# A change to a kernel

A Trainium2 kernel in raw Bass. Each change is traced through the code before it is run; then its result is given, and at the end why.

## The inputs

From the reference program:

~~~python
D_MODEL = 1024
BATCH = 1
SEQ = 512
DEPTH = 2
DEC_BATCH = 1
DEC_SEQ = 64
PAST_LEN = 1024
CHUNK = 64
N_PREV_CHUNKS = 8
N_BAND = N_PREV_CHUNKS + 1
BAND_ROWS = N_PREV_CHUNKS * CHUNK
D_MIX = D_MODEL
HEADS_A = 8
HEAD_DIM_A = 64
WIDTH_A = HEADS_A * HEAD_DIM_A
HEADS_R = 4
HEAD_DIM_R = 128
WIDTH_R = HEADS_R * HEAD_DIM_R
N_PROJ = 3 * WIDTH_A + 4 * WIDTH_R
REL_CLIP = 2 * CHUNK
D_FF = -(-8 * D_MODEL // (3 * 256)) * 256
ROPE_BASE = 10000.0
RMS_EPS = 1e-6
GN_EPS = 1e-5
NEG_INF = -1e30
kernel_name = "hybrid_band_attn_retention_stream_step"
_drawn_inputs = setup_inputs
def setup_inputs(seed: int = 0) -> dict:
    key = jax.random.key(seed)
    ks = jax.random.split(key, 16)
    a_rows = min(BAND_ROWS, PAST_LEN)
    nrm = lambda k, shape, s: jax.random.normal(k, shape, jnp.float32) * s
    return {
        "x_prompt": nrm(ks[0], (BATCH, SEQ, D_MODEL), 1.0),
        "x_sample": nrm(ks[1], (DEC_BATCH, DEC_SEQ, D_MODEL), 1.0),
        "cache_a_k": nrm(ks[2], (DEPTH, DEC_BATCH, a_rows, HEADS_A, HEAD_DIM_A), 1.0),
        "cache_a_v": nrm(ks[3], (DEPTH, DEC_BATCH, a_rows, HEADS_A, HEAD_DIM_A), 1.0),
        "state_ret": nrm(ks[4], (DEPTH, DEC_BATCH, HEADS_R, HEAD_DIM_R, HEAD_DIM_R), 0.5),
        "norm_mix": 1.0 + nrm(ks[5], (DEPTH, D_MODEL), 0.02),
        "w_in": nrm(ks[6], (DEPTH, D_MODEL, N_PROJ), D_MODEL ** -0.5),
        "q_norm": 1.0 + nrm(ks[7], (DEPTH, HEAD_DIM_A), 0.02),
        "k_norm": 1.0 + nrm(ks[8], (DEPTH, HEAD_DIM_A), 0.02),
        "rel_table": nrm(ks[9], (DEPTH, HEADS_A, 2 * REL_CLIP + 1), 0.1),
        "ret_norm": 1.0 + nrm(ks[10], (DEPTH, WIDTH_R), 0.02),
        "w_out": nrm(ks[11], (DEPTH, D_MIX, D_MODEL), D_MIX ** -0.5),
        "norm_ffn": 1.0 + nrm(ks[12], (DEPTH, D_MODEL), 0.02),
        "w_gate": nrm(ks[13], (DEPTH, D_MODEL, D_FF), D_MODEL ** -0.5),
        "w_up": nrm(ks[14], (DEPTH, D_MODEL, D_FF), D_MODEL ** -0.5),
        "w_down": nrm(ks[15], (DEPTH, D_FF, D_MODEL), D_FF ** -0.5),
    }
def setup_inputs(seed=0):
    import zlib
    import numpy as np
    out = dict(_drawn_inputs(seed))
    spreads = {}
    factors = {'q_norm': 8.0,
     'k_norm': 2.693,
     'rel_table': 4.834,
     'ret_norm': 4.476,
     'norm_ffn': 2.759,
     'cache_a_k': 8.0,
     'cache_a_v': 8.0}
    for name, (base, spread) in spreads.items():
        noise = np.random.default_rng([zlib.crc32(name.encode()), seed]).standard_normal(out[name].shape)
        drawn = base * np.exp(spread * noise) if base else spread * noise
        out[name] = __import__('jax').numpy.asarray(drawn.astype(out[name].dtype))
    for name, factor in factors.items():
        out[name] = (out[name] * factor).astype(out[name].dtype)
    return out
~~~

## The kernel

This version passes the check below. Parts that the changes do not touch are left out, as marked.

~~~python
import concourse.bass as bass
from concourse import mybir
from contextlib import ExitStack
F32 = mybir.dt.float32
F32R = mybir.dt.float32r
ALU = mybir.AluOpType
ACT = mybir.ActivationFunctionType
P = 128
DEPTH = 2
D = 1024
KD = D // P
SEQ, DEC = 512, 64
TOK = SEQ + DEC
HALF = TOK // 2
QT = SEQ // P
TT = QT + 1
HA, DA = 8, 64
HR, DR = 4, 128
WA, WR = HA * DA, HR * DR
# ... lines 20 to 24 left out
U_IN = (3 * WA + 4 * WR) // P
U_OUT = D // P
U_LAYER = U_IN + U_OUT + GROUPS * U_OUT
# ... lines 28 to 30 left out
RING = 2
STRIP = 5 * P
# ... lines 33 to 60 left out
def build(nc, x_prompt, x_sample, cache_k, cache_v, state_in, norm_mix, w_in, q_norm, k_norm, rel_table,
# ... lines 62 to 64 left out
    with ctx:
        ROW = TOK * 4
        base = (nc.sbuf_base + 31) // 32 * 32
        A_X = base
        A_MIX = A_X + KD * ROW
        A_SH = A_MIX + 2 * KD * ROW
        A_W = A_SH + 2 * KD * ROW + 2 * FT * ROW
        UNIT = FT * P * 4
        A_ATT = A_W + 3 * RING * UNIT
        A_STRIP = A_ATT + 2 * RING * 2 * SEQ * 4
        A_ROPE = A_STRIP + RING * STRIP * 4
        A_MISC = A_ROPE + 2 * ROW
        def place(name, shape, dt, at):
            return nc.alloc_sbuf_tensor_at(name, shape, dt, offset=at)
        nc.alloc_sbuf_tensor("arena", [P, (A_MISC - base) // 4], F32)
        x = place("x", [P, KD, TOK], F32, A_X)
        mix = place("mix", [P, KD, 2, TOK], F32R, A_MIX)
# ... lines 82 to 86 left out
        q_rev = place("q_rev", [P, WA // P, TOK], F32, A_SH + 8 * ROW)
        vt = place("vt", [P, 4, TOK], F32, A_SH + 12 * ROW)
        qk_ret = place("qk_ret", [P, 8, TOK], F32, A_SH + 16 * ROW)
        A_T = A_SH + 24 * ROW
        va = place("va", [P, TT, WA], F32, A_T)
# ... lines 92 to 97 left out
        A_S2 = A_T + 2 * TT * WA * 4
# ... lines 99 to 137 left out
        f_lo = {name: place(f"lo_{name}", [P, KH, P], F32R, A_LO + SLOT * i) for i, name in enumerate(FACTORS)}
        f_hi["A22"] = place("hi_A22", [P, KH, P], F32R, A_PAIR)
        f_lo["A22"] = place("lo_A22", [P, KH, P], F32R, A_PAIR + SLOT)
        w_sum = {name: place(f"sum_{name}", [P, KH * P], F32, at) for name, at in (
            ("S1", A_STRIP), ("S2", A_STRIP + SLOT), ("S3", A_PAIR + 2 * SLOT), ("S4", A_PAIR + 3 * SLOT))}
        p1_f = place("p1_f", [P, RING, HALF], F32, A_ROPE)
        p15_f = place("p15_f", [P, HALF], F32, A_ROPE + 2 * HROW)
        p16_f = place("p16_f", [P, HALF], F32, A_ROPE + 3 * HROW)
# ... lines 146 to 150 left out
        rsin = place("rsin", [P, TOK], F32, A_ROPE + ROW)
# ... lines 152 to 156 left out
        o_tok = place("o_tok", [P, RING, TT, P], F32, A_ATT + RING * 2 * SEQ * 4)
        s_run = place("s_run", [P, RING, QT - 1, DR], F32, A_ATT + RING * 2 * SEQ * 4 + RING * TT * P * 4)
        assert RING * (2 * TOK - P) <= RING * 2 * SEQ and RING * (TT * P + (QT - 1) * DR) <= RING * 2 * SEQ
# ... lines 160 to 165 stand in the diff
        gains = sb("gains", [P, DEPTH, GAINS])
        gain = sb("gain", [P, GAINS])
        root = sb("root", [P, TT])
# ... lines 169 to 179 left out
        def sem(name):
            return ctx.enter_context(nc.semaphore(name))
        raw_loaded = [sem(f"raw_loaded{s}") for s in range(RING)]
        hi_done, lo_done, w_used, evacuated = sem("hi_done"), sem("lo_done"), sem("w_used"), sem("evacuated")
# ... lines 184 to 197 left out
        ret_ready, tok_ps, tok_evac, g_silu = (sem(n) for n in ("ret_ready", "tok_ps", "tok_evac", "g_silu"))
        ka_out, va_out = sem("ka_out"), sem("va_out")
# ... lines 200 to 207 left out
        ot_out, ot_hi, ot_lo = sem("ot_out"), sem("ot_hi"), sem("ot_lo")
# ... lines 209 to 222 left out
            "p1_out", "p15_made", "p16_made", "c11_out", "c12_made", "c21_made", "c22_made", "gate_scaled", "down_scaled"))
        passed = {e.engine: sem(f"passed_{i}") for i, e in enumerate((nc.gpsimd, nc.scalar, nc.vector, nc.tensor, nc.sync))}
# ... lines 225 to 230 stand in the diff
            "mix_gains_in", "mix_gains_ps", "mix_gains_set", "rest_set", "x_sample_in"))
        block = ctx.enter_context(nc.Block())
        ident = cst[:, C_ID:C_ID + P]
        cos, sin = cst[:, C_COS:C_COS + SEQ], cst[:, C_SIN:C_SIN + SEQ]
        def dense(s):
            return ps[:, 2 * s:2 * s + 2, 0:HALF]
# ... lines 237 to 240 left out
        def x_count(l, which):
            return U_LAYER * l + (RING if which == 0 else U_IN + EV)
        def wait_apart(eng, *waits):
            for semaphore, count in waits:
# ... lines 245 to 250 stand in the diff
        OPERAND.update({name: (sums_b, i) for i, name in enumerate(("T2", "T3", "T4"))})
        FIRST_PAIRS = (("A11", "S1", "A12", "S2", "S4", "S3"), ("A11", "S1", "S2", "A12", "S4", "S3"))
        STEPS = ("A11", "A22", "S2", "S1", "A12", "S3", "S4")
        FACTOR_OF = {"A11": "B11", "A12": "B21", "A22": "T4", "S1": "T1", "S2": "T2", "S3": "T3", "S4": "B22"}
        class Pair:
            def __init__(self, i, off, g):
                self.i, self.off, self.g = i, off, g
                self.par, self.first = off % 2, isinstance(i, int) and 2 * i + off == 0
# ... lines 259 to 266 left out
            def at(self, name):
                if self.first:
                    return FIRST_PAIRS[self.g].index(name)
                return self.count(SEVEN, STEPS.index(name) - 1)
            def raw(self):
                return first_raw if self.first and self.g == 0 else pair_raw[self.par]
# ... lines 273 to 278 left out
        PAIRS = HA // 2
# ... lines 280 to 282 left out
        FIRST_HALF = 3 * WA // P
# ... lines 284 to 306 left out
        def _(sp):
            sp.dma_start(cst[:, C_ID:C_ID + P], const[:, C_ID:C_ID + P]).then_inc(ident_in, 16)
            def load(slot, n, src, dst, also=0):
                sp.wait_ge(hi_done, n + 1 + also)
                sp.wait_ge(lo_done, n + 1 + also)
                sp.dma_start(dst[slot][:], src).then_inc(raw_loaded[slot], 16)
            def load_in(l, c, s, also=0):
                load(s, U_LAYER * l + c + s,
                     w_in[l].rearrange("(k p) n -> p k n", p=P)[:, :, bass.ds((c + s) * P, P)], raw_of, also)
            for s in range(KD // 2):
                c = slice(2 * P * s, 2 * P * s + 2 * P)
                sp.dma_start(stage[:, 0:QT, c], x_prompt[0].rearrange("(t p) d -> p t d", p=P)[:, :, c]).then_inc(x_in[s], 16)
                if s == 0:
                    load_in(0, 0, 0, also=1)
            for l in range(DEPTH):
# ... lines 322 to 342 stand in the diff
                with sp.Fori(2, U_OUT // 2) as c2:
                    c = 2 * c2
                    for s in range(2):
                        load_out(c, s)
                for g in range(GROUPS):
# ... lines 348 to 351 left out
                    def load_pair(n, i, w):
                        col = bass.ds((n.count(1, 0) + g * FT) * P, P)
                        sp.dma_start(pair_raw[n.par][:, i].rearrange("p b (k n) -> p (b k) n", n=P),
                                     w[l].rearrange("(k p) n -> p k n", p=P)[:, :, col]).then_inc(pair_loaded[n.par], 16)
                    def load_next(n):
                        old = n.prev().prev()
                        wait_apart(sp, (f_lo_done, made + n.prev().at("A22") + 1))
                        wait_apart(sp, (w_summed, summed + old.count(4, 4)))
                        for i, w in enumerate((w_gate, w_up)):
                            load_pair(n, i, w)
                    if g:
                        wait_apart(sp, (lo_done, before + U_OUT))
                        for i, w in enumerate((w_gate, w_up)):
                            load_pair(Pair(0, 0, g), i, w)
                    if g == 0:
                        wait_apart(sp, (w_used, before + U_OUT))
                    else:
                        wait_apart(sp, (lo_done, before + U_OUT - 1))
# ... lines 370 to 384 left out
                    for s in range(2):
                        wait_apart(sp, (f_lo_done, made + (LAST.at("A22") if s == 0 else G_PROD - 1) + 1))
                        wait_apart(sp, (w_summed, summed + 4 * (FT - 1 + s)))
# ... lines 388 to 392 left out
            for c in range(KD - 1):
                cols = slice(P * c, P * c + P)
                sp.wait_ge(y_copied[0], c + 1)
                sp.dma_start(y_tok[:, :, cols], stage[:, 0:QT, cols]).then_inc(y_out, 16)
                sp.wait_ge(y_copied[1], c + 1)
                sp.dma_start(y_sample[0][:, cols], stage[0:DEC, QT, cols]).then_inc(y_out, 16)
            cols = slice(P * KD - P, P * KD)
            for i, some in enumerate((slice(0, QT - 1), slice(QT - 1, QT))):
                sp.wait_ge(y_copied[0], KD + i)
                sp.dma_start(y_tok[:, some, cols], stage[:, some, cols]).then_inc(y_out, 16)
            sp.wait_ge(y_out, 16 * (2 * KD + 1))
            sp.wait_ge(ka_out, 32 * DEPTH)
            sp.wait_ge(va_out, 32 * DEPTH)
            for s in range(RING):
                sp.wait_ge(st_stored[s], 2 * 16 * HR // RING * DEPTH)
        @block.gpsimd
        def _(pool):
            pool.dma_start(work[0:DEPTH * HA, 2, 0:2 * REL + 1], rel_table.rearrange("l h r -> (l h) r")).then_inc(rel_in, 16)
            at = DEPTH * (KD + WR // P)
            for src in (q_norm, k_norm):
                for half in range(2):
                    pool.dma_start(gain_rows[at:at + DEPTH, DA * half:DA * half + DA], src).then_inc(qk_gains_in, 16)
# ... lines 415 to 420 left out
            for l in range(DEPTH):
                def load_strips(p):
                    if p >= RING:
                        wait_apart(pool, (biased, NA * l + TT * (p - RING + 1)))
                    for hh in range(2):
                        window = lines[bass.ds(l * HA + 2 * p + hh, 1), 0:STRIP]
                        src = bass.AP(tensor=window.tensor, offset=window.offset, ap=[[1, P], [1, STRIP]])
                        pool.dma_start(strips[p % 2][:, hh, :], src).then_inc(strip_loaded[p % 2], 16)
                def mask_strips(p):
                    wait_apart(pool, (strip_loaded[p % 2], 32 * (PAIRS // RING) * l + 32 * (p // RING + 1)))
                    nc.gpsimd.memset(strips[p % 2][CHUNK:P, :, STRIP - CHUNK:STRIP], MASKED).then_inc(strip_masked, 1)
# ... lines 432 to 441 left out
                wait_apart(pool, (w_used, U_LAYER * l + RING + 1))
# ... lines 443 to 455 left out
                wait_apart(pool, (tok_evac, 3 * TT * l + 2 * TT))
# ... lines 457 to 459 left out
                for p in range(RING, PAIRS):
                    load_strips(p)
                    mask_strips(p)
# ... lines 463 to 468 stand in the diff
        @block.scalar
        def _(eng):
            def hi(slot, count, n, dst, src):
                eng.wait_ge(raw_loaded[slot], count)
                eng.wait_ge(w_used, n + 1)
                nc.scalar.activation(dst[slot][:], src[slot][:], ACT.Copy).then_inc(hi_done, 1)
            def norm_in(l, which, dst, k):
                eng.wait_ge(evacuated, x_count(l, which) + k + 1)
                nc.scalar.activation(dst[:, k, 0, :], x[:, k, :], ACT.Copy,
# ... lines 478 to 487 left out
            def tok_copy(l, group, dst, t):
                eng.wait_ge(tok_ps, 3 * TT * l + TT * group + t + 1)
                r = tok_rows(group, t)
                nc.scalar.activation(dst[0:r, t, :], ps[0:r, tok_bank(group, t), :], ACT.Copy).then_inc(tok_evac, 1)
# ... lines 492 to 494 left out
            at = 0
            for src in (norm_ffn, ret_norm):
                n = DEPTH * src.shape[1] // P
                eng.dma_start(gain_rows[at:at + n, :], src.rearrange("l (k p) -> (l k) p", p=P)).then_inc(gains_in, 16)
# ... lines 499 to 501 left out
            for k in range(KD):
                eng.wait_ge(x_ps, k + 1)
                nc.scalar.activation(x[:, k, SEQ:TOK], ps[:, 5 + 2 * (k % 2), 0:DEC], ACT.Copy).then_inc(x_tail, 1)
# ... lines 505 to 513 left out
            for l in range(DEPTH):
                def unit_hi(n):
                    in_hi(l, n)
# ... lines 517 to 535 left out
                nc.scalar.activation(spread_r[:], spread[:], ACT.Copy).then_inc(spread_set, 1)
                eng.wait_ge(qk_inv, l + 1)
                nc.scalar.activation(qk_hi_row[:], qk_col, ACT.Copy).then_inc(qk_hi, 1)
# ... lines 539 to 547 left out
                def cache_keys(p):
                    eng.wait_ge(kct_ps, HA // 2 * l + p + 1)
                    nc.scalar.activation(kc_t[:], ps[:, 7, :], ACT.Copy).then_inc(kct_evac, 1)
                def attn_out(p):
# ... lines 552 to 554 left out
                    nc.scalar.activation(q_rev[:, p, SEQ:TOK], backwards(ps[:, 7, 0:DEC], DEC), ACT.Copy).then_inc(ot_out, 1)
                def probs_out(k):
# ... lines 557 to 560 left out
                    if t < QT:
                        w = P * (t + 1)
                        nc.scalar.activation(pt[:, k % 2, :, 0:w], ps[:, 4:6, 0:w], ACT.Copy).then_inc(pt_out, 1)
                    else:
                        nc.scalar.activation(pt[:, k % 2, 0, :], ps[:, 4, :], ACT.Copy)
                        nc.scalar.activation(pt[0:DEC, k % 2, 1, 0:P], ps[0:DEC, 5, 0:P], ACT.Copy).then_inc(pt_out, 1)
# ... lines 567 to 581 left out
                for k in range(STEPS_A):
# ... lines 583 to 590 left out
                            tok_copy(l, 1, vr, t)
                    if 1 <= k <= NA:
                        probs_out(k - 1)
# ... lines 594 to 602 stand in the diff
                        eng.wait_ge(dec_st_ps, HR * l + h - 1)
                    c = C_KDEC + h
                    nc.scalar.activation(kd_tok[:, h % 2, 0:QT, :], ps[:, 0, :].rearrange("p (t n) -> p t n", t=QT), ACT.Copy,
                                         scale=cst[:, c:c + 1])
                    nc.scalar.activation(kd_tok[:, h % 2, QT, :], ps[:, 1, 0:P], ACT.Copy,
# ... lines 608 to 619 left out
                    eng.wait_ge(bn_done, HR * l + h + 1)
                    nc.scalar.activation(gnr[:], mv[:, :, 1], ACT.Sqrt, bias=cst[:, C_EPS + 1:C_EPS + 2]).then_inc(gn_root, 1)
                def gate_silu_of(h):
# ... lines 623 to 628 stand in the diff
                ret_keys(0)
                eng.wait_ge(ka_out, 32 * l + 32)
# ... lines 631 to 636 stand in the diff
                        group_root(h - 1)
                        group_normalise(h - 1)
                    half_unit(FIRST_R + 2 * h)
# ... lines 640 to 656 stand in the diff
                def operand_last():
                    c = KD - 1
                    eng.wait_ge(gains_set, 1)
                    eng.wait_ge(evacuated, x_count(l, 1) + c + 1)
                    eng.wait_ge(b_lo, (KD + 4) * l + c - 1)
                    nc.scalar.activation(h_f[:, h_row(c), :], x[:, c, :], ACT.Copy, scale=gain[:, KD + c:KD + c + 1]).then_inc(h_set, 1)
                def operand_hi(c):
                    eng.wait_ge(h_set, KD * l + c + 1)
                    if c < KH:
                        nc.scalar.activation(sums_a[:, 0, c, 0, :], h_f[:, h_row(c), 0:HALF], ACT.Copy)
                        last = nc.scalar.activation(sums_a[:, 3, c, 0, :], t_f[:, 0, c, :], ACT.Copy)
                    else:
                        last = nc.scalar.activation(sums_a[:, 1:3, c - KH, 0, :], halves(h_f[:, h_row(c), :]), ACT.Copy)
# ... lines 670 to 675 left out
                def rms_rows(l):
                    eng.wait_ge(rms_bcast, 2 * l + 2)
                    nc.scalar.activation(row_f[:, 0:SEQ], ps[:, 7, :], ACT.Copy)
                    nc.scalar.activation(row_f[:, SEQ:TOK], ps[:, 6, P:P + DEC], ACT.Copy).then_inc(rms_row, 1)
                def sum_hi(t, some, count):
                    eng.wait_ge(t_set, 2 * KH * l + count)
                    nc.scalar.activation(sums_b[:, t, some, 0, :], t_f[:, 1 + t, some, :], ACT.Copy).then_inc(b_hi, 1)
                def factor_hi(g, n, name, free=None):
                    if name[0] == "S":
                        eng.wait_ge(w_summed, group_no(l, g) * (4 * FT) + n.count(4, int(name[1])))
                        src = w_sum[name][:]
                    else:
                        eng.wait_ge(pair_loaded[n.par], pair_count(l, g, n))
                        src = n.raw()[:, int(name[1]) - 1, int(name[2]) - 1]
                    if free:
                        eng.wait_ge(*free)
                    nc.scalar.activation(f_hi[name].rearrange("p k n -> p (k n)"), src, ACT.Copy).then_inc(f_hi_done, 1)
# ... lines 693 to 697 left out
                for c in range(U_OUT):
# ... lines 699 to 702 left out
                    if c == U_OUT - 1:
                        eng.wait_ge(w_used, U_LAYER * l + FIRST_DOWN + RING)
# ... lines 705 to 709 left out
                for g in range(GROUPS):
# ... lines 711 to 713 left out
                    def product_1(n):
                        eng.wait_ge(products, made + n.at("A11") + 1)
                        if not (n.first or n.prev().first):
                            eng.wait_ge(c21_made, nth + n.count(1, -1))
                        nc.scalar.activation(p1_f[:, n.par, :], ps[:, BANK_1, 0:HALF], ACT.Copy).then_inc(p1_out, 1)
                    def corner_11(n):
                        eng.wait_ge(products, made + n.at("A12") + 1)
                        if not n.first:
                            eng.wait_ge(act_f, nth + n.count(1, 0))
                        nc.scalar.activation(work[:, 0, 0:HALF], ps[:, BANK_1, 0:HALF], ACT.Copy).then_inc(c11_out, 1)
# ... lines 724 to 726 left out
                    def act_high(n):
                        wait_apart(eng, (act_f, nth + n.count(1, 1)))
                        nc.scalar.activation(act[:, bass.ds(n.count(1, 0), 1), 0, :].rearrange("p a b -> p (a b)"), work[:, 2, :],
                                             ACT.Copy).then_inc(act_hi, 1)
# ... lines 731 to 735 left out
                    first = Pair(0, 0, g)
# ... lines 737 to 819 left out
        def _(dve):
# ... lines 821 to 880 left out
            at = 0
# ... lines 882 to 888 left out
            for l in range(DEPTH):
# ... lines 890 to 898 left out
                nc.vector.tensor_tensor(halves(qk[:, 2, :]), ps[:, 4:6, 0:HALF], halves(row_f[:]), ALU.mult).then_inc(evacuated, 1)
# ... lines 900 to 918 left out
                def half_unit(i):
                    n, half = FIRST_HALF + i // 2, i % 2
                    c = slice(HALF * half, HALF * half + HALF)
                    bank = ps[:, half_bank(i), 0:HALF]
# ... lines 923 to 927 left out
                    if n < FIRST_HALF + 8:
# ... lines 929 to 933 left out
                        nc.vector.tensor_tensor(vt[H:P, 0, c], bank[0:H, :], rsin[0:H, c], ALU.mult).then_inc(out, 1)
                        dve.wait_ge(*(out, U_LAYER * l + n + EV + 1) if half else (out, UNITS_H * l + n - FIRST_HALF + 1))
                        nc.vector.tensor_tensor(dst, dst, vt[:, 0, c], ALU.add).then_inc(ret_ready, 1)
                    else:
# ... lines 938 to 941 left out
                        nc.vector.tensor_tensor(dst, bank, row_f[:, c], ALU.mult).then_inc(out, 1)
                    if half == 0:
                        unit_lo(n + 1)
                def qk_normalise(i):
# ... lines 946 to 948 left out
                    src = (qk[:, j, 0:SEQ], qk[:, j, SEQ:TOK])
# ... lines 950 to 957 left out
                    nc.vector.scalar_tensor_tensor(dst, src[1], g, ps[:, b + 1, 0:DEC], ALU.mult, ALU.mult).then_inc(qk_normed, 1)
# ... lines 959 to 966 left out
                def decode_queries(p):
# ... lines 968 to 973 left out
                    nc.vector.tensor_copy(qbd[DA:P, p % 2, DA:P], q_rev[DA:P, p, SEQ:TOK]).then_inc(qbd_ready, 1)
                def add_bias(k):
                    p, t = ITEMS_A[k]
                    waits = [(s_ps, NA * l + k + 1)]
                    if t == 0:
                        waits.append((strip_masked, PAIRS * l + p + 1))
# ... lines 980 to 983 left out
                    for hh in range(2):
                        if t < QT:
                            r, w = slice(0, P), P * (t + 1)
                            src, bias, dst = ps[:, 2 + hh, 0:w], strip[:, hh, STRIP - w:STRIP], sc[:, k % 2, hh, 0:w]
                            c = hh
                        else:
                            r = head_rows(hh)
                            src, bias = ps[r, 2:4, 0:HALF], halves(strip[P - DEC:P, hh, 0:TOK])
                            dst = halves(sc_dec[r, k % 2, 0:TOK])
                            c = 0
                        last = nc.vector.tensor_tensor_reduce(out=dst, in0=src, in1=bias, scale=1.0, scalar=3e38, op0=ALU.add,
                                                              op1=ALU.min, accum_out=least[r, k % 2, c:c + 1])
                    last.then_inc(biased, 1)
                def scale_probs(k):
# ... lines 998 to 1003 left out
                        e = sc[:, k % 2, hh, 0:P * (t + 1)] if t < QT else sc_dec[:, k % 2, 0:TOK]
                        last = nc.vector.tensor_scalar(e, e, rsum[:, k % 2, hh:hh + 1], None, ALU.mult)
# ... lines 1006 to 1012 stand in the diff
                    if k - 1 in AT_A:
                        half_unit(PRE + AT_A.index(k - 1))
# ... lines 1015 to 1049 left out
                def group_stats(h):
                    dve.wait_ge(sv_done, HR * l + h + 1)
                    for t in range(TT):
                        last = nc.vector.bn_stats(bn[:, t, :], ret_tile(t))
                    last.then_inc(bn_parts, 1)
                    wait_apart(dve, (bn_parts, HR * l + h + 1))
                    for t in range(TT):
                        last = nc.vector.bn_aggr(mv[:, t, :], bn[:, t, :])
                    last.then_inc(bn_done, 1)
# ... lines 1059 to 1070 left out
                def gated_lo(h):
                    dve.wait_ge(or_hi, HR * l + h + 1)
                    nc.vector.tensor_tensor(mix[:, 4 + h, 1, :], gate[:, h, :], mix[:, 4 + h, 0, :].bitcast(F32), ALU.subtract).then_inc(or_lo, 1)
# ... lines 1074 to 1096 left out
                nc.vector.memset(p_ret[0:DEC, :, SEQ:TOK], 0.0)
                query_decay(0)
                for h in range(HR):
# ... lines 1100 to 1105 stand in the diff
                        gated(h - 1)
                    states(h)
# ... lines 1108 to 1121 stand in the diff
                gated_lo(HR - 1)
                def add_to_x(n, s, c):
                    projected(n)
# ... lines 1125 to 1127 left out
                def operand(c):
# ... lines 1129 to 1131 left out
                    if c < KH:
                        nc.vector.tensor_scalar(h, x[:, c, :], g, None, ALU.mult).then_inc(h_scaled, 1)
                        dve.wait_ge(h_scaled, KH * l + c + 1)
                        nc.vector.tensor_tensor(t_f[:, 0, c, :], h[:, HALF:TOK], h[:, 0:HALF], ALU.subtract).then_inc(h_set, 1)
# ... lines 1136 to 1139 left out
                def operand_sum_2(j):
                    c = KH + j
                    dve.wait_ge(h_set, KD * l + c + 1)
                    nc.vector.tensor_tensor(t_f[:, 1, j, :], h_f[:, h_row(c), HALF:TOK], t_f[:, 0, j, :], ALU.subtract).then_inc(t_set, 1)
                def operand_sums_34(j):
# ... lines 1145 to 1147 left out
                    nc.vector.tensor_tensor(t_f[:, 3, j, :], h[:, 0:HALF], t_f[:, 1, j, :], ALU.subtract).then_inc(t_set, 1)
# ... lines 1149 to 1157 left out
                def sum_lo(t, some, count):
                    dve.wait_ge(b_hi, PARTS * l + KD + count)
                    nc.vector.tensor_tensor(sums_b[:, t, some, 1, :], t_f[:, 1 + t, some, :], sums_b[:, t, some, 0, :].bitcast(F32),
                                            ALU.subtract).then_inc(b_lo, 1)
# ... lines 1162 to 1166 left out
                def weight_sum(g, n, name):
# ... lines 1168 to 1171 left out
                    if not n.first:
                        wait_apart(dve, (f_lo_done, G_PROD * group_no(l, g) + n.prev().at(name) + 1))
                    if which in (2, 4):
                        wait_apart(dve, (w_summed, count + n.count(4, which - 1 if which == 2 else 2)))
                    in0, in1, op = {1: (raw[:, 1, 0], raw[:, 1, 1], ALU.add), 2: (w_sum["S1"][:], raw[:, 0, 0], ALU.subtract),
                                    3: (raw[:, 0, 0], raw[:, 1, 0], ALU.subtract), 4: (raw[:, 0, 1], w_sum["S2"][:], ALU.subtract)}[which]
                    nc.vector.tensor_tensor(w_sum[name][:], in0, in1, op).then_inc(w_summed, 1)
                def factor_lo(g, n, name, index):
                    dve.wait_ge(f_hi_done, G_PROD * group_no(l, g) + index + 1)
                    src = w_sum[name][:] if name[0] == "S" else n.raw()[:, int(name[1]) - 1, int(name[2]) - 1]
                    nc.vector.tensor_tensor(f_lo[name].rearrange("p k n -> p (k n)"), src,
                                            f_hi[name].rearrange("p k n -> p (k n)").bitcast(F32), ALU.subtract).then_inc(f_lo_done, 1)
# ... lines 1184 to 1190 stand in the diff
                        unit_lo(FIRST_OUT + c + 2)
                    if c < U_OUT - 1:
                        operand(c)
# ... lines 1194 to 1217 left out
                for g in range(GROUPS):
                    made = G_PROD * group_no(l, g)
                    nth = FT * group_no(l, g)
                    first = Pair(0, 0, g)
                    LAST = Pair(0, FT - 1, g)
                    def product_done(n, name):
                        dve.wait_ge(products, made + n.at(name) + 1)
                    def ours(semaphore, n, more=1):
                        dve.wait_ge(semaphore, nth + n.count(1, more))
                    def made_15(n):
# ... lines 1228 to 1231 left out
                        nc.vector.tensor_tensor(p15_f[:], ps[:, BANK_5, 0:HALF], p1_f[:, n.par, :], ALU.add).then_inc(p15_made, 1)
                    def made_16(n):
# ... lines 1234 to 1237 left out
                        nc.vector.tensor_tensor(p16_f[:], ps[:, BANK_6[n.par], 0:HALF], p1_f[:, n.par, :], ALU.add).then_inc(p16_made, 1)
                    def corner_12(n):
# ... lines 1240 to 1243 left out
                        nc.vector.tensor_tensor(work[:, 0, HALF:TOK], ps[:, BANK_5, 0:HALF], p16_f[:], ALU.add).then_inc(c12_made, 1)
                    def corner_22(n):
                        product_done(n, "S3")
                        ours(p15_made, n)
                        if not n.first:
                            ours(act_f, n, 0)
                        nc.vector.tensor_tensor(work[:, 1, HALF:TOK], ps[:, BANK_6[n.par], 0:HALF], p15_f[:], ALU.add).then_inc(c22_made, 1)
                    def corner_21(n):
                        dve.wait_ge(products, made + (n.next().at("A22") + 1 if n is not LAST else G_PROD))
                        nc.vector.tensor_tensor(work[:, 1, 0:HALF], ps[:, BANK_6[n.par], 0:HALF], p1_f[:, n.par, :], ALU.add).then_inc(c21_made, 1)
# ... lines 1254 to 1264 left out
                    def act_low(n):
                        ours(act_hi, n)
                        a = act[:, bass.ds(n.count(1, 0), 1), :, :]
                        nc.vector.tensor_tensor(a[:, :, 1, :].rearrange("p a b -> p (a b)"), work[:, 2, :],
                                                a[:, :, 0, :].rearrange("p a b -> p (a b)").bitcast(F32), ALU.subtract).then_inc(act_lo, 1)
# ... lines 1270 to 1283 left out
                    if g:
                        for i in range(1, 5):
                            weight_sum(g, first, f"S{i}")
# ... lines 1287 to 1289 left out
                    made_15(first)
# ... lines 1291 to 1293 left out
                    made_16(first)
                    if g == 0:
                        sum_lo(2, slice(0, KH), 4)
                        rms_invert(l, 1)
# ... lines 1298 to 1308 stand in the diff
                    follow(first, "S3")
                    follow(first, "S4")
                    if g == 0:
                        dve.wait_ge(rms_row, 2 * l + 2)
                    scale_gate(first)
                    def steps(n):
# ... lines 1315 to 1327 left out
                        corner_22(n)
# ... lines 1329 to 1374 left out
                    for c in range(U_OUT):
# ... lines 1376 to 1382 left out
                        if l + 1 < DEPTH:
                            if c == U_OUT - 2:
                                in_lo(l + 1, 0)
                            norm_lo(l + 1, 0, mix, c)
# ... lines 1387 to 1394 left out
        def _(pe):
            PASSES = ((0, 0), (0, 1), (1, 0))
# ... lines 1397 to 1406 stand in the diff
                pe.wait_ge(lo_done, n + RING + 1)
                if bank is None:
                    pe.wait_ge(evacuated, n + EV - 1)
                    bank = 2 * slot
                for k in range(nk):
                    if ready:
                        ready(k)
                    if midway and k == nk // 2:
                        midway()
                    last = passes(bank, slot, k, nk, src)
                last.then_inc(w_used, 1)
# ... lines 1418 to 1430 left out
            def to_tokens(l, group, tiles, some=range(TT)):
                for t in some:
                    before = [u for u in range(t) if tok_bank(group, u) == tok_bank(group, t)]
                    if before:
                        wait_apart(pe, (tok_evac, 3 * TT * l + TT * group + before[-1] + 1))
# ... lines 1436 to 1439 left out
            pe.sem_inc(w_used, RING)
# ... lines 1441 to 1473 left out
            last.then_inc(w_used, 1)
# ... lines 1475 to 1479 left out
            for l in range(DEPTH):
# ... lines 1481 to 1508 left out
                def half_unit(i):
                    n, half = FIRST_HALF + i // 2, i % 2
# ... lines 1511 to 1523 left out
                    last.then_inc(w_used if half else half_ps, 1)
# ... lines 1525 to 1611 left out
                for k in range(STEPS_A):
# ... lines 1613 to 1622 left out
                    if k == 1:
                        pe.wait_ge(tok_evac, 3 * TT * l + 2 * TT)
# ... lines 1625 to 1637 left out
                def ret_scores(h):
                    if h:
                        pe.wait_ge(decayed, HR * l + h)
                        pe.wait_ge(evacuated, U_LAYER * l + U_IN - HR + h + EV)
# ... lines 1642 to 1678 left out
                pe.wait_ge(evacuated, U_LAYER * l + U_IN - HR + EV)
# ... lines 1680 to 1684 left out
                pe.wait_ge(ot_out, PAIRS * l + PAIRS)
                to_tokens(l, 2, vt, range(3, TT))
                ret_scores(0)
                for h in range(HR):
# ... lines 1689 to 1692 left out
                    else:
                        pe.wait_ge(tok_evac, 3 * TT * l + 3 * TT - 1)
                    half_unit(FIRST_R + 2 * h)
                    if h == 0:
                        pe.wait_ge(tok_evac, 3 * TT * l + 3 * TT)
# ... lines 1698 to 1704 left out
                def mixed(k):
                    if k < 4:
                        pe.wait_ge(ot_lo, HA // 2 * l + k + 1)
                    else:
                        pe.wait_ge(or_lo, HR * l + k - 3)
                pe.wait_ge(evacuated, U_LAYER * l + U_IN + EV)
                pe.wait_ge(lo_done, U_LAYER * l + FIRST_OUT + RING + 1)
# ... lines 1712 to 1728 stand in the diff
                        unit(U_LAYER * l + c + (FIRST_OUT + s), s, KD, mix)
                PARTS = KD + 4
                NEEDS = {"A11": KH, "S1": KH, "A12": KD + 1, "S4": KD + 1, "S2": KD + 2, "S3": KD + 3, "A22": KD + 4}
                for g in range(GROUPS):
# ... lines 1733 to 1736 left out
                    def product(n, name, index, bank, start, *waits):
# ... lines 1738 to 1740 left out
                        tile, at = OPERAND[FACTOR_OF[name]]
                        for k in range(KH):
                            for i, (w, part) in enumerate(PASSES):
                                last = nc.tensor.matmul(ps[:, bank, 0:HALF], (f_hi, f_lo)[w][name][:, k, :], tile[:, at, k, part, :],
# ... lines 1745 to 1747 left out
                    def first_product(name, bank, start, *waits):
                        if g == 0:
                            waits += ((b_lo, PARTS * l + NEEDS[name]),)
                        product(Pair(0, 0, g), name, FIRST_PAIRS[g].index(name), bank, start, *waits)
# ... lines 1752 to 1768 left out
                    def steps(n, after_first=False):
                        old, bank = n.prev(), BANK_6[n.par]
# ... lines 1771 to 1773 left out
                        product(n, "S2", n.at("S2"), bank, True, *waits)
# ... lines 1775 to 1838 left out
def tables():
    import numpy as np
    half = DR // 2
# ... lines 1842 to 1893 left out
~~~

## The check

Each version is built for the chip and then run in the instruction-level simulator with its race detector on. The run must end, and the outputs must be finite and agree with the reference within bounds. A version can fail by a data race, a semaphore race, a deadlock, NaN or inf, wrong values, a read of memory that it has not written, or a refusal by the build. The simulator fills memory that was never written with NaN and refuses most reads of bytes that still belong to an earlier tile.

## Change 1, to the kernel above

~~~diff
--- before.py
+++ after.py
@@ -160,6 +160,8 @@
         sc_dec = sc.rearrange("p r a b -> p r (a b)")
         strip_odd = place("strip_odd", [P, 2, STRIP], F32, A_STRIP)
         strips = (strip_even, strip_odd)
+        att = [place(f"att{p}", [P, 2, TOK], F32R, at) for p, at in enumerate((A_T, A_T + 2 * ROW, A_S2, A_STRIP))]
+        assert 2 * 2 * ROW <= TT * WA * 4 and 2 * ROW <= RING * STRIP * 4
         qk_masked_row, qk_root_col, qk_col = work[:, 0, :], work[:, 1, :], work[:, 2, :]
         mix_gain_rows = pt[0:DEPTH * KD, 0, 0, 0:P]
         gain_rows = pt[P // 2:P // 2 + DEPTH * (GAINS - KD), 0, 0, 0:P]
@@ -225,6 +227,7 @@
         y_ps, y_out = sem("y_ps"), sem("y_out")
         y_copied = [sem(f"y_copied{i}") for i in range(2)]
         y_last = sem("y_last")
+        att_moved = sem("att_moved")
         rows_set = sem("rows_set")
         last_ps, last_x, qk_gains_in = sem("last_ps"), sem("last_x"), sem("qk_gains_in")
         mix_gains_in, mix_gains_ps, mix_gains_set, rest_set, x_sample_in = (sem(n) for n in (
@@ -245,6 +248,7 @@
                 eng.wait_ge(semaphore, count)
             eng.sem_inc(passed[eng.engine], 1)
         FIRST_OUT = U_IN
+        VALUES_AT = 3 * WA // P + 8
         FIRST_DOWN = U_IN + U_OUT
         BANK_1, BANK_5, BANK_6 = 4, 5, (3, 0)
         OPERAND = {name: (sums_a, i) for i, name in enumerate(("B11", "B21", "B22", "T1"))}
@@ -322,21 +326,25 @@
                 if l:
                     load_in(l, 0, 0, also=1)
                 load_in(l, 0, 1)
-                with sp.Fori(1, U_IN // 2) as c2:
+                with sp.Fori(1, VALUES_AT // 2) as c2:
+                    c = 2 * c2
+                    for s in range(2):
+                        load_in(l, c, s)
+                sp.wait_ge(tok_evac, 3 * TT * l + TT)
+                sp.dma_start(nv_prompt[l, 0].rearrange("(t p) h d -> p t (h d)", p=P), va[:, 0:QT, :]).then_inc(va_out, 16)
+                sp.dma_start(nv_sample[l, 0].rearrange("p h d -> p (h d)"), va[0:DEC, QT, :]).then_inc(va_out, 16)
+                with sp.Fori(VALUES_AT // 2, U_IN // 2) as c2:
                     c = 2 * c2
                     for s in range(2):
                         load_in(l, c, s)
                 def load_out(c, s):
                     load(s, U_LAYER * l + FIRST_OUT + c + s,
                          w_out[l].rearrange("(k p) n -> p k n", p=P)[:, :, bass.ds((c + s) * P, P)], raw_of)
-                for s in range(2):
-                    load_out(0, s)
-                sp.wait_ge(tok_evac, 3 * TT * l + TT)
-                sp.dma_start(nv_prompt[l, 0].rearrange("(t p) h d -> p t (h d)", p=P), va[:, 0:QT, :]).then_inc(va_out, 16)
-                sp.dma_start(nv_sample[l, 0].rearrange("p h d -> p (h d)"), va[0:DEC, QT, :]).then_inc(va_out, 16)
-                for s in range(2):
-                    load_out(2, s)
+                for c in (0, 2):
+                    for s in range(2):
+                        load_out(c, s)
                 wait_apart(sp, (evacuated, U_LAYER * l + U_IN + EV + 1))
+                wait_apart(sp, (att_moved, 16 * PAIRS * (l + 1)))
                 for i, w in enumerate((w_gate, w_up)):
                     sp.dma_start(first_raw[:, i].rearrange("p b (k n) -> p (b k) n", n=P),
                                  w[l].rearrange("(k p) n -> p k n", p=P)[:, :, 0:P]).then_inc(pair_loaded[0], 16)
@@ -463,6 +471,11 @@
                     load_cached_values(p)
                     load_cached_keys(p)
                 for h in range(HR):
+                    if h == HR - 1:
+                        wait_apart(pool, (w_used, U_LAYER * l + U_IN + RING))
+                        wait_apart(pool, (ot_lo, PAIRS * l + PAIRS))
+                        for p in range(PAIRS):
+                            pool.dma_start(mix[:, p, :, :], att[p][:]).then_inc(att_moved, 16)
                     wait_apart(pool, (st_done, HR * l + h + 1))
                     for i, dst in enumerate((ns_prompt, ns_sample)):
                         pool.dma_start(dst[l, 0, h], st_out[:, h % RING, i, :]).then_inc(st_stored[h % RING], 16)
@@ -594,9 +607,8 @@
                     if k in AT_A:
                         half_unit(PRE + AT_A.index(k))
                 def attn_hi(p):
-                    eng.wait_ge(w_used, U_LAYER * l + U_IN + RING)
                     eng.wait_ge(ot_out, HA // 2 * l + p + 1)
-                    nc.scalar.activation(mix[:, p, 0, :], q_rev[:, p, :], ACT.Copy).then_inc(ot_hi, 1)
+                    nc.scalar.activation(att[p][:, 0, :], q_rev[:, p, :], ACT.Copy).then_inc(ot_hi, 1)
                 def ret_keys(h):
                     eng.wait_ge(kd_ps, HR * l + h + 1)
                     if h >= RING:
@@ -623,6 +635,7 @@
                     eng.wait_ge(evacuated, U_LAYER * l + U_IN - HR + h + EV + 1)
                     nc.scalar.activation(gate[:, h, :], gate[:, h, :], ACT.Silu).then_inc(g_silu, 1)
                 def ret_hi(h):
+                    eng.wait_ge(w_used, U_LAYER * l + U_IN + RING)
                     eng.wait_ge(or_done, HR * l + h + 1)
                     nc.scalar.activation(mix[:, 4 + h, 0, :], gate[:, h, :], ACT.Copy).then_inc(or_hi, 1)
                 attn_out(PAIRS - 1)
@@ -631,6 +644,8 @@
                 for t in range(TT):
                     tok_copy(l, 2, vr, t)
                 sqrt_table()
+                eng.wait_ge(va_out, 32 * l + 32)
+                attn_hi(0)
                 for h in range(HR):
                     if h:
                         ret_keys(h)
@@ -640,17 +655,15 @@
                     if h:
                         gate_silu_of(h - 1)
                         sqrt_table()
-                for p in range(PAIRS):
-                    attn_hi(p)
-                for h in range(HR - 2):
+                    if h + 1 < HR:
+                        attn_hi(h + 1)
+                for h in range(HR - 1):
                     ret_hi(h)
+                unit_hi(FIRST_OUT + 1)
                 group_root(HR - 1)
-                ret_hi(HR - 2)
                 group_normalise(HR - 1)
-                unit_hi(FIRST_OUT + 1)
                 gate_silu_of(HR - 1)
                 ret_hi(HR - 1)
-                eng.wait_ge(va_out, 32 * l + 32)
                 for s in range(RING):
                     eng.wait_ge(st_stored[s], 2 * 16 * HR // RING * l + 2 * 16 * HR // RING)
                 first_sum = 2 * (KD - 1) * l + KD - 1
@@ -1006,7 +1019,7 @@
                     last.then_inc(p_scaled, 1)
                 def attn_lo(p):
                     dve.wait_ge(ot_hi, HA // 2 * l + p + 1)
-                    nc.vector.tensor_tensor(mix[:, p, 1, :], q_rev[:, p, :], mix[:, p, 0, :].bitcast(F32), ALU.subtract).then_inc(ot_lo, 1)
+                    nc.vector.tensor_tensor(att[p][:, 1, :], q_rev[:, p, :], att[p][:, 0, :].bitcast(F32), ALU.subtract).then_inc(ot_lo, 1)
                 for k in range(STEPS_A + 1):
                     if k < NA:
                         add_bias(k)
@@ -1100,6 +1113,7 @@
                     mask_scores(h)
                     if h:
                         group_factors(h - 1)
+                    attn_lo(h)
                     half_unit(FIRST_R + 2 * h)
                     running_states(h)
                     if h:
@@ -1108,14 +1122,10 @@
                     if h + 1 < HR:
                         query_decay(h + 1)
                     half_unit(FIRST_R + 2 * h + 1)
-                    if h + 1 < HR:
-                        group_stats(h)
-                for p in range(PAIRS - 1):
-                    attn_lo(p)
-                group_stats(HR - 1)
-                attn_lo(PAIRS - 1)
+                    group_stats(h)
+                gated_lo(0)
                 group_factors(HR - 1)
-                for h in range(HR - 1):
+                for h in range(1, HR - 1):
                     gated_lo(h)
                 unit_lo(FIRST_OUT + 1)
                 gated(HR - 1)
@@ -1184,7 +1194,7 @@
                 def first_pair_lo(g, names):
                     for name in names:
                         factor_lo(g, Pair(0, 0, g), name, FIRST_PAIRS[g].index(name))
-                dve.wait_ge(va_out, 32 * l + 32)
+                dve.wait_ge(att_moved, 16 * PAIRS * (l + 1))
                 for c in range(U_OUT):
                     add_to_x(U_LAYER * l + FIRST_OUT + c, c % 2 if c else 3, c)
                     if c + 2 < U_OUT:
@@ -1298,11 +1308,11 @@
                     follow(first, "A11")
                     weight_sum(g, first.next(), "S1")
                     follow(first, "A22")
+                    corner_22(first)
                     weight_sum(g, first.next(), "S2")
                     corner_12(first)
                     follow(first, "S2")
                     weight_sum(g, first.next(), "S3")
-                    corner_22(first)
                     follow(first, "S1")
                     weight_sum(g, first.next(), "S4")
                     follow(first, "A12")
@@ -1397,10 +1407,12 @@
             def weights(part, slot, nk):
                 return ((hi_of, lo_of) if nk == KD else (hi_down, lo_down))[part][slot]
             def passes(bank, slot, k, nk, src):
+                return tile_passes(bank, slot, k, nk, src[:, k])
+            def tile_passes(bank, slot, k, nk, tile):
                 for i, (w, part) in enumerate(PASSES):
                     for half in range(2):
                         last = nc.tensor.matmul(ps[:, bank + half, 0:HALF], weights(w, slot, nk)[:, k, :],
-                                                src[:, k, part, HALF * half:HALF * half + HALF],
+                                                tile[:, part, HALF * half:HALF * half + HALF],
                                                 start=k == 0 and i == 0, stop=k == nk - 1 and i == 2)
                 return last
             def unit(n, slot, nk, src, ready=None, bank=None, midway=None):
@@ -1712,17 +1724,18 @@
                 pe.wait_ge(st_sum, HR * l + HR)
                 for k in range(KD - 1):
                     mixed(k)
-                    passes(6, 0, k, KD, mix)
+                    tile_passes(6, 0, k, KD, att[k] if k < PAIRS else mix[:, k])
                 ret_out(HR - 1)
                 pe.wait_ge(lo_done, U_LAYER * l + FIRST_OUT + RING + 2)
                 for k in range(KH):
-                    passes(2, 1, k, KD, mix)
+                    tile_passes(2, 1, k, KD, att[k])
                 mixed(KD - 1)
                 passes(6, 0, KD - 1, KD, mix).then_inc(w_used, 1)
                 for k in range(KH, KD):
                     last = passes(2, 1, k, KD, mix)
                 last.then_inc(w_used, 1)
                 wait_apart(pe, (or_done, HR * l + HR))
+                wait_apart(pe, (att_moved, 16 * PAIRS * (l + 1)))
                 with pe.Fori(1, U_OUT // 2) as c2:
                     c = 2 * c2
                     for s in range(2):
~~~

### Trace

1. Hunks in order.
 - Four `att` buffers, F32R `[P,2,TOK]`, at `A_T`, `A_T + 2 * ROW`, `A_S2` and `A_STRIP`.
 - Semaphore `att_moved`; constant `VALUES_AT` = 12 + 8 = 20.
 - sp: the `va` stores move between loads of units 19 and 20; `first_raw` also waits `att_moved`.
 - pool: before the last state store, four DMAs copy `att[p]` to `mix[:, p]`.
 - scalar: `attn_hi` writes `att`; `w_used` wait moves to `ret_hi`, `va_out` wait moves before `attn_hi(0)`; `attn_hi(h+1)`, `ret_hi` and `unit_hi` are reordered.
 - vector: `attn_lo(h)` enters the head loop, `group_stats` runs for all h, `gated_lo(0)` moves earlier, `va_out` becomes `att_moved`, and `corner_22(first)` moves up.
 - tensor: `tile_passes`; units 0 and 1 of w_out read `att` for k < 4; a wait on `att_moved` precedes the Fori.

2. Sizes. ROW = 576·4 = 2304, so one `att` is 4608 bytes. `att0` and `att1` take 9216 of `va`'s 5·512·4 = 10240. `att3` takes 4608 of the 5120 of `strip_odd`. `att2` starts just after the two 10240-byte token buffers; its tenant there is in left-out lines. Nothing new is allocated beyond the arena.

3. Does `attn_hi(0)` overwrite `va` while it is read? The readers are the stores and the attention matmuls. Scalar passes `eng.wait_ge(va_out, 32 * l + 32)` first, which is both stores in full. It also has run `attn_out(PAIRS - 1)`, whose input is the last attention result from a tensor queue whose matmuls complete in program order. Both readers are behind the write.

4. Can the earlier `va` store hang sp? At that point loads through unit 19 are issued, and the wait is `tok_evac >= 3*TT*l + TT`, i.e. group 0, made from units up to 11. None of it needs unit 20. Scalar's wait for `va_out` sits after all attention steps, so group 0's copies are already past. Units 20 to 27 then load as before (c2 = 10..13). No cycle.

5. `att3` over `strip_odd`: `attn_hi(3)` runs at the end of h = 2. The last reader of that strip is `add_bias` for p = 3, which fed the probabilities that fed `ot_out` of pair 3, which scalar itself has incremented after waiting. Ordered. Next, `w_sum["S1"]` and `["S2"]` share `A_STRIP`; vector writes them only after `att_moved` and after `add_to_x` has seen unit `FIRST_OUT` finish. All `att` reads by tensor, unit 1's four included, are issued before the matmul that carries `passes(6, 0, KD - 1, KD, mix).then_inc(w_used, 1)`, so that one increment covers them.

6. `att2` at `A_S2`: it is written at the end of h = 1. Which tensors live there, and whether one is alive during retention, stands in left-out lines (99 to 137). `p_ret`, `o_tok` and `s_run` fit `A_ATT` by the printed assert, so the printed retention scratch is elsewhere. The `2 * ROW <= RING * STRIP * 4` assert would also fit `strip_even`. No conflict shows.

7. Vector against scalar in the head loop. h = 0: `attn_lo(0)` needs `ot_hi` 4l+1, which scalar raises before its loop. h = 1: `attn_lo(1)` needs `attn_hi(1)` at the end of scalar's trip 0, which asks nothing of vector's head loop. h = 3: `attn_lo(3)` needs the end of scalar trip 2, whose needs include `group_root(1)` (`bn_done` from vector trip 1), `group_normalise(1)` (after `group_factors(1)` in vector trip 2) and `gate_silu_of(1)` (gate evacuated in trip 1). `group_factors(2)` before it needs `group_root(2)`, at the start of scalar trip 3, which lies after `attn_hi(3)`. All needs point backward.

8. Tail. `group_stats(3)` now precedes `gated_lo(0)`. It needs `sv_done`; in the old order `gated_lo(0)` also came after it, so tensor's `mixed(4)` was already behind those statistics. `gated_lo(0)` needs `or_hi` 4l+1 from `ret_hi(0)`, which needs `w_used` 36-per-layer prefix plus 28 + RING: all w_in units, whose last half is vector's trip 3 partner and not blocked by the tail. `ret_hi(2)` needs `or_done` from `gated(2)`, in vector trip 3. `unit_hi(FIRST_OUT + 1)` asks `w_used >= n + 1`, met by the last w_in unit; `group_factors(3)` then gets `group_root(3)`. No loop.
 Correction: the layer prefix is `U_LAYER * l`, not 36; the argument does not use its value.

9. The pool copy. It writes `mix[:, 0:4]`, last read by w_in units; `wait_apart(pool, (w_used, U_LAYER * l + U_IN + RING))` covers these. It reads `att`, finished by `ot_lo` = 4l+4, and `ot_lo` follows `ot_hi`. Source and destination are both F32R; the Trainium skill's DMA page says a float32r destination always counts as a cast and that casts need GpSimd, which is the issuer. Runs are 4608 contiguous bytes in 128 partitions, dim 0 the partition. The rounded hi and lo values are unchanged by another rounding.

10. Is `att_moved` sound with four DMAs in flight? The DMA page warns that partial counts on a shared semaphore tell nothing; every wait asks 64(l+1), all four in full. Layer 1's copies start only after layer 0's were awaited by tensor. While pool waits for them to start, state stores h = 0..2 are already issued, and scalar's `st_stored` wait comes at its tail. `ot_lo` and `w_used` do not depend on the last store.

11. Who else relied on the removed `va_out` wait of vector? `att_moved` follows `ot_lo`, then `ot_hi`, then scalar's `va_out`; the order is kept transitively. `first_raw` on sp waits both `evacuated` for unit `FIRST_OUT` (tensor reads of `att`) and `att_moved` (DMA reads).

12. Tensor. Unit 0 waits `ot_lo` for each k < 4, reads `att[k][:, part, ...]`, the same shape as `mix[:, k]`. Unit 1 reads `att[0..3]`, KH = 4 (half of KD), then `mix` 4..7, after `mixed(KD - 1)`. The Fori reads `mix[:, 0:4]` only after the 64(l+1) wait. `src[:, k]` then a three-index slice is an ordinary view.

13. `corner_22(first)` moved up. It waits `product_done(n, "S3")`: index 5 in both rows of `FIRST_PAIRS`, so `products >= made + 6`. Does S3 need vector work now behind it? S3 adds to bank 3, whose S2 value was read by `made_16`, before. Its T3 part and the last `sum_lo(2, ..., 4)` also come before. S4 at index 4 goes to bank 5, where `made_15` has read; it must not need `corner_12`, since `corner_12` itself waits on S4's sum. The first pair's low factors other than A22 should come from `first_pair_lo` with index 0..5; `follow` carries the first pair's A22 and the next pair's others in `STEPS` order. Its calls and tensor's waits (1752 to 1768) are left out; nothing printed makes S3 await `c12_made` or the next pair's S2.
 The move only delays `weight_sum(first.next(), "S2")`, which feeds a product after S3. Output `work[:, 1, HALF:TOK]` is disjoint from `corner_12`'s `work[:, 0, HALF:TOK]`, and A22's later add into bank 3 gets `c22_made` sooner.

14. Layer 1 reuse: scalar's new `va` copies and pool's new strips come after layer 0's w_out and FFN, in which vector's first `add_to_x` and tensor's w_out units from 2 on come after `att_moved`. Ordered.

15. Weighing: no fault is met on the printed lines. The riskiest new access is the pool copy into `mix[:, 0:4]` beside tensor, closed by `wait_apart(pe, (att_moved, 16 * PAIRS * (l + 1)))`. The remaining risks are the hidden tenant of `A_S2` and hidden waits of S3 around the moved `corner_22`. The forecast is that the version will pass.

Verdict before the run: it passes the check (chance of passing: 78 in 100).

### Result

The version passed the check. It also gave the right result on a Trainium2 chip.

## Why change 1 passed

A near version deadlocked:

~~~text
DeadlockException: Deadlock detected!
simulate(): machine quiescent with 21 timeline(s) still parked — deadlock:
  core 0 I-1334: parked on SemWait { wait: SyncWait { sync_type: semaphore, id: 147, ant_name: Some("va_out"), wait_mode: sem_ge_imm, wait_value: Some(32), wait_reg: None }, receive_overhead_ns: 4 }
  core 0 I-163: parked on SemWait { wait: SyncWait { sync_type: semaphore, id: 102, ant_name: Some("hi_done"), wait_mode: sem_ge_reg, wait_value: None, wait_reg: Some("SP_tmp_160") }, receive_overhead_ns: 0 }
[cut]
~~~

From that version to this one:

~~~diff
--- before.py
+++ after.py
@@ -249,4 +249,5 @@
             eng.sem_inc(passed[eng.engine], 1)
         FIRST_OUT = U_IN
+        VALUES_AT = 3 * WA // P + 8
         FIRST_DOWN = U_IN + U_OUT
         BANK_1, BANK_5, BANK_6 = 4, 5, (3, 0)
@@ -326,5 +327,12 @@
                     load_in(l, 0, 0, also=1)
                 load_in(l, 0, 1)
-                with sp.Fori(1, U_IN // 2) as c2:
+                with sp.Fori(1, VALUES_AT // 2) as c2:
+                    c = 2 * c2
+                    for s in range(2):
+                        load_in(l, c, s)
+                sp.wait_ge(tok_evac, 3 * TT * l + TT)
+                sp.dma_start(nv_prompt[l, 0].rearrange("(t p) h d -> p t (h d)", p=P), va[:, 0:QT, :]).then_inc(va_out, 16)
+                sp.dma_start(nv_sample[l, 0].rearrange("p h d -> p (h d)"), va[0:DEC, QT, :]).then_inc(va_out, 16)
+                with sp.Fori(VALUES_AT // 2, U_IN // 2) as c2:
                     c = 2 * c2
                     for s in range(2):
@@ -333,11 +341,7 @@
                     load(s, U_LAYER * l + FIRST_OUT + c + s,
                          w_out[l].rearrange("(k p) n -> p k n", p=P)[:, :, bass.ds((c + s) * P, P)], raw_of)
-                for s in range(2):
-                    load_out(0, s)
-                sp.wait_ge(tok_evac, 3 * TT * l + TT)
-                sp.dma_start(nv_prompt[l, 0].rearrange("(t p) h d -> p t (h d)", p=P), va[:, 0:QT, :]).then_inc(va_out, 16)
-                sp.dma_start(nv_sample[l, 0].rearrange("p h d -> p (h d)"), va[0:DEC, QT, :]).then_inc(va_out, 16)
-                for s in range(2):
-                    load_out(2, s)
+                for c in (0, 2):
+                    for s in range(2):
+                        load_out(c, s)
                 wait_apart(sp, (evacuated, U_LAYER * l + U_IN + EV + 1))
                 wait_apart(sp, (att_moved, 16 * PAIRS * (l + 1)))
~~~

The change moves scalar's `eng.wait_ge(va_out, 32 * l + 32)` from its tail to just before `attn_hi(0)`, ahead of the head loop with its `half_unit` calls. The wait is needed because `att[0]` lies on `va`. That makes the place of sp's `va` stores critical: sp's `load` waits on `hi_done`, which scalar raises.

In the near version the stores followed the whole `sp.Fori(1, U_IN // 2)` and `load_out(0, s)`. Its message shows I-1334 on `va_out` 32, which among the printed lines only scalar's wait in layer 0 asks for, and I-163 on `hi_done` with the value in register `SP_tmp_160`, which is sp inside the rolled load loop ahead of the stores. So sp waited for high parts that scalar makes only after its `va_out` wait, while scalar waited for stores behind those loads.

`VALUES_AT` is 12 + 8 = 20. `sp.Fori(1, VALUES_AT // 2)` loads units 2 to 19; then come the stores, and `Fori(VALUES_AT // 2, U_IN // 2)` loads 20 to 27. The stores now wait only for those earlier loads and `tok_evac` group 0, and the passing run shows that neither needs work that scalar does after its `va_out` wait.

The rule comes from the code and the message: an engine's in-order waits must not sit ahead of work that another engine's wait needs when what they wait for itself stands behind that other wait. Another new hazard, pool's copy into `mix[:, 0:4]`, is held by the `w_used`, `ot_lo` and `att_moved` waits.

The trace in hindsight. One statement is false, without harm to the verdict: step 13 says that the move of `corner_22(first)` only delays `weight_sum(first.next(), "S2")`, but it also puts `corner_12(first)`, `follow(first, "S2")` and `weight_sum(first.next(), "S3")` behind it. Step 4 decided it: the stores stand after unit 19, and scalar's `va_out` wait comes after the attention steps. It tested `tok_evac` but did not name the `hi_done` waits of the loads ahead of the stores, the edge on which the near version hung, so the real risk was closed only in part.

Step 6 rested on left-out lines for the tenant of `A_S2`, and step 13 for the waits around S3. Step 14's order for layer 1's strips rests on pool's printed wait on `w_used` ahead of the calls, since `load_strips` has none for p below `RING`. The pass settles these doubts for the simulator; the correct chip output shows no harm in that run.

To carry over. When a wait for a store moves earlier on one engine, list every wait ahead of that store on its issuing queue, the load loop's buffer-free waits included, and check that the waiting engine has already done the work they need.
